# Per-sequence state updates: a four-block masked value tile with row-sliced contraction in both mixers

A Trainium2 kernel in raw Bass, reviewed for correctness before it was run.

## The reference

~~~python
import math
import jax, jax.numpy as jnp
from jax import lax
import numpy as np
D_MODEL = 2048
BATCH = 1
SEQ = 512
DEPTH = 1
DEC_BATCH = 8
DEC_SEQ = 8
PAST_LEN = 4096
PAGE_SIZE = 128
N_META = 16
MIX_WIDTH = D_MODEL
GDN_HEAD_DIM = 128
GDN_HEADS = (MIX_WIDTH // 2) // GDN_HEAD_DIM
GDN_KEY_W = GDN_HEADS * GDN_HEAD_DIM
GDN_VAL_W = GDN_HEADS * GDN_HEAD_DIM
HG_HEAD_DIM = 128
HG_EXPAND = 128
HG_HEADS = (MIX_WIDTH - GDN_VAL_W) // HG_HEAD_DIM
HG_KEY_W = HG_HEADS * HG_EXPAND
HG_VAL_W = HG_HEADS * HG_HEAD_DIM
CONV_W = 4
CHUNK = 64
D_FF = 4 * D_MODEL
EPS = 1e-6
SPLIT_SIZES = (GDN_KEY_W, GDN_KEY_W, GDN_VAL_W, GDN_VAL_W, GDN_HEADS, GDN_HEADS,
               HG_KEY_W, HG_KEY_W, HG_VAL_W, HG_VAL_W)
N_IN = 2 * GDN_KEY_W + 2 * GDN_VAL_W + 2 * GDN_HEADS + 2 * HG_KEY_W + 2 * HG_VAL_W
kernel_name = "hymba_gdn_hgrn2_decoder_step"
def rmsnorm(x, w):
    xf = x.astype(jnp.float32)
    y = xf * lax.rsqrt(jnp.mean(xf * xf, axis=-1, keepdims=True) + EPS)
    return (y * w.astype(jnp.float32)).astype(x.dtype)
def l2norm(x):
    return x * lax.rsqrt(jnp.sum(x * x, axis=-1, keepdims=True) + EPS)
def gated_head_norm(o, z, w):
    y = o * lax.rsqrt(jnp.mean(o * o, axis=-1, keepdims=True) + EPS)
    return y * w.astype(jnp.float32) * jax.nn.silu(z.astype(jnp.float32))
def causal_conv(u, buf, w):
    full = jnp.concatenate([buf.astype(u.dtype), u], axis=1)
    C = u.shape[-1]
    out = lax.conv_general_dilated(full, w.astype(u.dtype)[:, None, :], window_strides=(1,),
                                   padding='VALID', dimension_numbers=('NWC', 'WIO', 'NWC'),
                                   feature_group_count=C)
    return jax.nn.silu(out), full[:, -(CONV_W - 1):]
def _chunks(t, chunk):
    B, L = t.shape[:2]
    t = t.reshape((B, L // chunk, chunk) + t.shape[2:])
    perm = (1, 0, 3, 2) + tuple(range(4, t.ndim))
    return t.transpose(perm)
def _unchunk(t):
    n, B, H, C, V = t.shape
    return t.transpose(1, 0, 3, 2, 4).reshape(B, n * C, H, V)
def gdn_chunked(q, k, v, beta, g, S0, chunk):
    V = v.shape[-1]
    incl = jnp.tril(jnp.ones((chunk, chunk), bool))
    strict = jnp.tril(jnp.ones((chunk, chunk), bool), -1)
    eye = jnp.eye(chunk, dtype=jnp.float32)
    def step(S, xs):
        qc, kc, vc, bc, gc = xs
        b = jnp.cumsum(gc, axis=-1)
        diff = b[..., :, None] - b[..., None, :]
        decay = jnp.exp(jnp.where(incl, diff, -jnp.inf))
        kb = kc * bc[..., None]
        A = jnp.where(strict, jnp.einsum('bhtk,bhsk->bhts', kb, kc) * decay, 0.0)
        rhs = jnp.concatenate([vc * bc[..., None], kb * jnp.exp(b)[..., None]], axis=-1)
        sol = lax.linalg.triangular_solve(A + eye, rhs, left_side=True, lower=True,
                                          unit_diagonal=True)
        U, W = sol[..., :V], sol[..., V:]
        v_new = U - jnp.einsum('bhck,bhkv->bhcv', W, S)
        qk = jnp.einsum('bhtk,bhsk->bhts', qc, kc) * decay
        o = (jnp.einsum('bhck,bhkv->bhcv', qc * jnp.exp(b)[..., None], S)
             + jnp.einsum('bhts,bhsv->bhtv', qk, v_new))
        bl = b[..., -1:]
        S_new = (jnp.exp(bl)[..., None] * S
                 + jnp.einsum('bhck,bhcv->bhkv', kc * jnp.exp(bl - b)[..., None], v_new))
        return S_new, o
    xs = (_chunks(q, chunk), _chunks(k, chunk), _chunks(v, chunk),
          _chunks(beta, chunk), _chunks(g, chunk))
    S, o = lax.scan(step, S0, xs)
    return S, _unchunk(o)
def hgrn2_chunked(q, k, v, g, S0, chunk):
    incl = jnp.tril(jnp.ones((chunk, chunk), bool))[..., None]
    def step(S, xs):
        qc, kc, vc, gc = xs
        b = jnp.cumsum(gc, axis=-2)
        diff = b[..., :, None, :] - b[..., None, :, :]
        decay = jnp.exp(jnp.where(incl, diff, -jnp.inf))
        A = jnp.einsum('bhtk,bhsk,bhtsk->bhts', qc, kc, decay)
        o = (jnp.einsum('bhck,bhkv->bhcv', qc * jnp.exp(b), S)
             + jnp.einsum('bhts,bhsv->bhtv', A, vc))
        bl = b[..., -1:, :]
        S_new = (jnp.exp(bl[..., 0, :])[..., None] * S
                 + jnp.einsum('bhck,bhcv->bhkv', kc * jnp.exp(bl - b), vc))
        return S_new, o
    xs = (_chunks(q, chunk), _chunks(k, chunk), _chunks(v, chunk), _chunks(g, chunk))
    S, o = lax.scan(step, S0, xs)
    return S, _unchunk(o)
def token_mixer(h, conv_buf, s_gdn, s_hg, lb, w_in, conv_w, a_log, dt_bias,
                gdn_norm_w, hg_norm_w, w_out, segments):
    B, L, _ = h.shape
    f32 = jnp.float32
    proj = h @ w_in
    parts, off = [], 0
    for s in SPLIT_SIZES:
        parts.append(proj[..., off:off + s])
        off += s
    qg, kg, vg, zg, bg, ag, qh, fh, ih, zh = parts
    qkv, new_buf = causal_conv(jnp.concatenate([qg, kg, vg], axis=-1), conv_buf, conv_w)
    qkv = qkv.astype(f32)
    q = l2norm(qkv[..., :GDN_KEY_W].reshape(B, L, GDN_HEADS, GDN_HEAD_DIM)) * (GDN_HEAD_DIM ** -0.5)
    k = l2norm(qkv[..., GDN_KEY_W:2 * GDN_KEY_W].reshape(B, L, GDN_HEADS, GDN_HEAD_DIM))
    v = qkv[..., 2 * GDN_KEY_W:].reshape(B, L, GDN_HEADS, GDN_HEAD_DIM)
    beta = jax.nn.sigmoid(bg.astype(f32))
    g = -jnp.exp(a_log.astype(f32)) * jax.nn.softplus(ag.astype(f32) + dt_bias.astype(f32))
    fgate = lb + (1.0 - lb) * jax.nn.sigmoid(fh.astype(f32))
    gh = jnp.log(fgate).reshape(B, L, HG_HEADS, HG_EXPAND)
    kh = (1.0 - fgate).reshape(B, L, HG_HEADS, HG_EXPAND)
    qhh = qh.astype(f32).reshape(B, L, HG_HEADS, HG_EXPAND)
    vh = ih.astype(f32).reshape(B, L, HG_HEADS, HG_HEAD_DIM)
    s_gdn = s_gdn.astype(f32)
    s_hg = s_hg.astype(f32)
    og_list, oh_list, start = [], [], 0
    for length, chunk in segments:
        sl = slice(start, start + length)
        s_gdn, o1 = gdn_chunked(q[:, sl], k[:, sl], v[:, sl], beta[:, sl], g[:, sl], s_gdn, chunk)
        s_hg, o2 = hgrn2_chunked(qhh[:, sl], kh[:, sl], vh[:, sl], gh[:, sl], s_hg, chunk)
        og_list.append(o1)
        oh_list.append(o2)
        start += length
    og = gated_head_norm(jnp.concatenate(og_list, axis=1),
                         zg.reshape(B, L, GDN_HEADS, GDN_HEAD_DIM), gdn_norm_w)
    oh = gated_head_norm(jnp.concatenate(oh_list, axis=1),
                         zh.reshape(B, L, HG_HEADS, HG_HEAD_DIM), hg_norm_w)
    mix = jnp.concatenate([og.reshape(B, L, GDN_VAL_W), oh.reshape(B, L, HG_VAL_W)],
                          axis=-1).astype(h.dtype)
    return mix @ w_out, new_buf, s_gdn, s_hg
def run_trunk(x, conv_st, gdn_st, hg_st, segments, norm1_w, w_in, conv_w, a_log, dt_bias,
              gdn_norm_w, hgrn_lb, hgrn_norm_w, w_out, norm2_w, w_up, w_down, final_norm_w):
    p = jax.nn.softmax(hgrn_lb.astype(jnp.float32), axis=0)
    lb_all = jnp.cumsum(p, axis=0) - p[0]
    new_conv, new_gdn, new_hg = [], [], []
    for l in range(DEPTH):
        h = rmsnorm(x, norm1_w[l])
        mix, c, sg, sh = token_mixer(h, conv_st[l], gdn_st[l], hg_st[l], lb_all[l], w_in[l],
                                     conv_w[l], a_log[l], dt_bias[l], gdn_norm_w[l],
                                     hgrn_norm_w[l], w_out[l], segments)
        x = x + mix
        u = jax.nn.relu(rmsnorm(x, norm2_w[l]) @ w_up[l])
        x = x + (u * u) @ w_down[l]
        new_conv.append(c)
        new_gdn.append(sg)
        new_hg.append(sh)
    return (rmsnorm(x, final_norm_w), jnp.stack(new_conv), jnp.stack(new_gdn), jnp.stack(new_hg))
def setup_inputs(seed: int = 0) -> dict:
    key = jax.random.key(seed)
    ks = jax.random.split(key, 20)
    f32 = jnp.float32
    nrm = lambda k, shape, s: jax.random.normal(k, shape, f32) * s
    dt = jnp.exp(jax.random.uniform(ks[9], (DEPTH, GDN_HEADS), f32)
                 * (math.log(0.1) - math.log(0.001)) + math.log(0.001))
    return {
        "x_prompt": nrm(ks[0], (BATCH, SEQ, D_MODEL), 1.0),
        "x_sample": nrm(ks[1], (DEC_BATCH, DEC_SEQ, D_MODEL), 1.0),
        "state_gdn_conv": nrm(ks[2], (DEPTH, DEC_BATCH, CONV_W - 1, 3 * GDN_KEY_W), 1.0),
        "state_gdn": nrm(ks[3], (DEPTH, DEC_BATCH, GDN_HEADS, GDN_HEAD_DIM, GDN_HEAD_DIM), 0.1),
        "state_hgrn": nrm(ks[4], (DEPTH, DEC_BATCH, HG_HEADS, HG_EXPAND, HG_HEAD_DIM), 0.5),
        "meta_tokens": nrm(ks[5], (N_META, D_MODEL), 1.0),
        "norm1_w": 1.0 + nrm(ks[6], (DEPTH, D_MODEL), 0.02),
        "w_in": nrm(ks[7], (DEPTH, D_MODEL, N_IN), D_MODEL ** -0.5),
        "conv_w": nrm(ks[8], (DEPTH, CONV_W, 3 * GDN_KEY_W), 0.5),
        "a_log": jnp.log(jax.random.uniform(ks[10], (DEPTH, GDN_HEADS), f32, 1.0, 16.0)),
        "dt_bias": dt + jnp.log(-jnp.expm1(-dt)),
        "gdn_norm_w": 1.0 + nrm(ks[11], (DEPTH, GDN_HEAD_DIM), 0.02),
        "hgrn_lb": nrm(ks[12], (DEPTH, HG_KEY_W), 0.1),
        "hgrn_norm_w": 1.0 + nrm(ks[13], (DEPTH, HG_HEAD_DIM), 0.02),
        "w_out": nrm(ks[14], (DEPTH, MIX_WIDTH, D_MODEL), MIX_WIDTH ** -0.5),
        "norm2_w": 1.0 + nrm(ks[15], (DEPTH, D_MODEL), 0.02),
        "w_up": nrm(ks[16], (DEPTH, D_MODEL, D_FF), D_MODEL ** -0.5),
        "w_down": nrm(ks[17], (DEPTH, D_FF, D_MODEL), D_FF ** -0.5),
        "final_norm_w": 1.0 + nrm(ks[18], (D_MODEL,), 0.02),
    }
def reference(x_prompt, x_sample, state_gdn_conv, state_gdn, state_hgrn, meta_tokens, norm1_w,
              w_in, conv_w, a_log, dt_bias, gdn_norm_w, hgrn_lb, hgrn_norm_w, w_out, norm2_w,
              w_up, w_down, final_norm_w):
    B = x_prompt.shape[0]
    xp = jnp.concatenate([jnp.broadcast_to(meta_tokens.astype(x_prompt.dtype)[None],
                                           (B, N_META, D_MODEL)), x_prompt], axis=1)
    zc = jnp.zeros((DEPTH, B, CONV_W - 1, 3 * GDN_KEY_W), x_prompt.dtype)
    zg = jnp.zeros((DEPTH, B, GDN_HEADS, GDN_HEAD_DIM, GDN_HEAD_DIM), jnp.float32)
    zh = jnp.zeros((DEPTH, B, HG_HEADS, HG_EXPAND, HG_HEAD_DIM), jnp.float32)
    yp, pc, pg, ph = run_trunk(xp, zc, zg, zh, [(N_META, N_META), (SEQ, CHUNK)], norm1_w, w_in,
                               conv_w, a_log, dt_bias, gdn_norm_w, hgrn_lb, hgrn_norm_w, w_out,
                               norm2_w, w_up, w_down, final_norm_w)
    ys, sc, sg, sh = run_trunk(x_sample, state_gdn_conv, state_gdn, state_hgrn,
                               [(DEC_SEQ, DEC_SEQ)], norm1_w, w_in, conv_w, a_log, dt_bias,
                               gdn_norm_w, hgrn_lb, hgrn_norm_w, w_out, norm2_w, w_up, w_down,
                               final_norm_w)
    return (yp[:, N_META:], ys, pc.astype(x_prompt.dtype), pg.astype(state_gdn.dtype),
            ph.astype(state_hgrn.dtype), sc.astype(state_gdn_conv.dtype),
            sg.astype(state_gdn.dtype), sh.astype(state_hgrn.dtype))
_drawn_inputs = setup_inputs
def setup_inputs(seed=0):
    import zlib
    import numpy as np
    out = dict(_drawn_inputs(seed))
    spreads = {}
    factors = {'gdn_norm_w': 6.81, 'hgrn_norm_w': 6.804, 'norm2_w': 3.26, 'final_norm_w': 2.834}
    for name, (base, spread) in spreads.items():
        noise = np.random.default_rng([zlib.crc32(name.encode()), seed]).standard_normal(out[name].shape)
        drawn = base * np.exp(spread * noise) if base else spread * noise
        out[name] = __import__('jax').numpy.asarray(drawn.astype(out[name].dtype))
    for name, factor in factors.items():
        out[name] = (out[name] * factor).astype(out[name].dtype)
    return out
~~~

## The kernel before

This version passed the check below.

Parts that the change does not touch are left out, as marked.

~~~python
from contextlib import ExitStack
import concourse.bass as bass
from concourse import mybir
F32 = mybir.dt.float32
F32R = mybir.dt.float32r
U8 = mybir.dt.uint8
ALU = mybir.AluOpType
ACT = mybir.ActivationFunctionType
AX = mybir.AxisListType
P = 128
D = 2048
KT = D // P
SB, ST = 8, 8
NS, NM, NP_ = SB * ST, 16, 512
T0 = NS + NM
N = T0 + NP_
HALF = N // 2
NW = 5
HEADS = 8
N_IN = 8208
DFF = 4 * D
GK = HEADS * P
HG0 = 4 * GK + 2 * HEADS
TAPS = 4
PRE = TAPS - 1
USEQ = PRE + ST
UP0 = SB * USEQ
UW = UP0 + PRE + NM + NP_
CW = UW - PRE
UK = 8
RAW = 4
EPS = 1e-6
BIG = 1e18
LEVELS = [1, 2, 4, 8, 16, 32, 64]
TN = N - NM
TH = TN // 2
KP = KT // 2
FORMS = 7
UP_PAIRS = DFF // P // 2
CHUNKS = UP_PAIRS // KP
PAIRS = UP_PAIRS + CHUNKS * KP
BLOCKS = 6
IN_UNITS = 2 + 16 * HEADS
# ... lines 44 to 46 left out
K_ORDER = list(range(KT))
MIX_GROUPS = [(0, 4), (4, 7), (8, 12), (12, 15)]
UB = [0, 1, 2, 4, 5, 6, 7]
BLOCK_AT = [2, 3, 0, 1, 4, 5]
LATE_SPLITS = {"l2": (8,), "l4": (9,), "l8": (10,), "l16": (11,), "l32": (12,), "l64": (13,), "o": (14,), "out": (15,)}
SPLITS_HI = {"gates": (7,), **LATE_SPLITS}
SPLITS_LO = {"gates_b": (7,), **LATE_SPLITS}
EARLY = 8
EARLY_HI = {"turn_v": 0, "diag": 1, "l2": 2, "l8": 3, "l32": 4, "l64": 5, "o": 6}
EARLY_LO = {"turn_k": 0, "diag": 1, "l2": 2, "l8": 3, "l32": 4, "l64": 5, "o": 6}
FILL_TO = {"gates": 7, "turn_v": 13, "turn_k": 16, "diag": 20, "l1": 24, "l2": 29, "l4": 34, "l8": 39, "l16": 45, "l32": 51,
           "l64": 56, "o": 60, "out": 64, "st0": 71}
OUT_STEPS = ([(0, k) for k in range(KP - 1)] + [(1, k) for k in range(6)] + [(0, KP - 1)] + [(1, k) for k in range(6, KP)]
             + [(q, k) for q in range(2, EARLY) for k in range(KP)]
             + [(q, k) for q in range(EARLY, 2 * EARLY) for k in range(KP, KT)]
             + [(q, k) for q in range(2 * EARLY, EARLY + KT) for k in range(KT)])
PART_AT = [(0, 288), (11520, 288), (576, 288), (1152, 288), (10592, 288), (12200, 288), (12776, 288), (11168, 2184)]
F_ORDER = ([f"{i}_{k}" for k in range(KP - 1) for i in range(3)]
           + ["3a", "0_7", "1_7", "3b", "2_7", "4", "5a", "5b", "6"])
VEC_ROWS = 3 * KT + HEADS + 2
# ... lines 67 to 82 left out
STEPS = PAIRS - UP_PAIRS
FIRST_FORMS = len(F_ORDER) + FORMS
# ... lines 85 to 88 left out
    return 2 if p >= UP_PAIRS and p - UP_PAIRS + KP > UP_PAIRS else 1
def block_count(n):
    return 16 * sum(block_loads(m) for m in range(n % BLOCKS, n + 1, BLOCKS))
def step_forms(t, group):
    return FIRST_FORMS + 2 * (t - 1) + 1 + group
def w0(c):
    return 0 if c == 0 else T0 + P * (c - 1)
def wn(c):
    return T0 if c == 0 else P
MASK_STEPS = 5 + 2 + 4 + 5 + 4 + 1 + len(LEVELS) * (3 + NW) + NW
def settle(eng, spare, steps, name, h):
    i = steps.names.index(name)
    if i or not isinstance(h, int) or h:
        eng.wait_ge(steps.sem, h * steps.n + i)
    steps.done(eng.tensor_tensor(spare[:, 0:1], spare[:, 1:2], spare[:, 1:2], ALU.add), name)
class Steps:
    def __init__(self, sem, names):
        self.sem, self.names, self.n = sem, list(names), len(names)
        self.next = 0
        assert len(set(self.names)) == self.n
    def done(self, ins, name):
        assert self.names[self.next % self.n] == name, (self.names[self.next % self.n], name)
# ... lines 111 to 114 left out
def spread(stages, first, last):
    n = len(stages)
    return {s: first + (i * (last - first)) // max(n - 1, 1) for i, s in enumerate(stages)}
INV = [b for b in LEVELS if b > 1]
T_STEPS = [f"{s}{b}" for b in INV[:-1] for s in ("p", "tp", "t")]
GDN_STAGES = {"gates": 0, "conv_out": 4, "norms": 15, "rows": 16, "scores": 20, "turn_v": 22, "turn_k": 23, "ws0": 23,
              "turn_r0": 24,
              **spread(["t1"] + T_STEPS + ["p64", "tp64", "vn0", "st0"]
                       + [f"{s}_{c}" for c in range(1, NW) for s in ("ws", "vn", "st")], 25, 57),
              "stb": 58, "out": 61}
HG_STAGES = {"gates": 0, "conv_in": 5, "gates_b": 8, "turn_v": 10, "turn_k": 18, "stw": 20, "diag": 22,
             **spread([f"l{b}" for b in LEVELS] + ["o", "out", "st0"], 24, 58)}
START_PE = ["conv_rows", "vec_rows"] + [f"turn{k}" for k in range(KT)] + ["rstd", "cols"]
START_ACT = ["ln", "exp", "a", "lb", "b_exp", "b_ln", "b_sig", "s_exp", "s_ln", "e_exp"]
START_DVE = ["params", "ssq0"] + [f"x{k}" for k in range(KT)] + ["ssum", "diag", "rstd", "lb0", "lb1", "lb2", "lb3",
             "one_lb", "dt", "clamp", "abs", "soft", "g", "b", "e_arg", "cols"]
GDN_PE = (["conv_in", "conv_out", "norms", "scores", "turn_v", "turn_k", "ws0", "turn_r0", "t1"] + T_STEPS
          + ["p64", "tp64", "vn0", "o0", "st0"] + [f"{s}_{c}" for c in range(1, NW) for s in ("ws", "vn", "st", "o")]
          + ["stb", "out"])
GDN_ACT = (["exp", "ln", "sig", "conv_out", "zexp", "zln", "zsig", "decay", "square", "eb", "rln", "rexp", "vt", "r0", "t1"] + [f"{s}{b}" for b in INV[:-1] for s in ("p", "t")] + ["p64", "vn0"]
           + [f"{s}_{c}" for c in range(1, NW) for s in ("vn", "o")] + ["osq", "oln", "oexp"])
GDN_DVE = (["conv_in", "conv_0", "conv_1", "conv_2", "last", "diff", "clamp", "zclamp", "qkv", "zs", "dm", "vb", "kn",
            "kb", "qn", "keb", "qe", "at", "qkd", "tt0", "tt1", "kd", "o0s", "r0"] + ["t2", "t4", "t8", "sb_scale", "t16", "t32"]
           + ["tt64", "vx0", "vx", "sc_0", "o0"] + [f"{s}_{c}" for c in range(1, NW) for s in ("r", "sc")]
           + ["sb", "y1", "y"])
GDN_POOL = [f"x{b}" for b in INV]
HG_PE = ["turn_v", "turn_k", "stw", "diag"] + [f"l{b}" for b in LEVELS] + ["o0", "o", "out", "st0"]
HG_ACT = (["exp", "zexp", "ln", "lnlb", "sig", "zln", "zsig", "eb", "kdexp", "vt"] + [f"e{b}" for b in LEVELS]
          + ["o0", "o", "osq", "oln", "oexp"])
LEVEL_DVE = [s for i, b in enumerate(LEVELS[1:]) for s in ([f"a{LEVELS[i]}", f"q{b}", f"kk{b}"] + ([f"arg{2 * b}"] if b < 64 else []))]
HG_DVE = (["clamp", "zclamp", "g", "b", "k0", "k", "kdarg", "kd", "arg1", "vx", "kdt", "q1", "arg2", "sc_0"]
          + [f"sc_{c}" for c in range(1, NW)] + ["diag", "qe", "zs"] + LEVEL_DVE + ["a64"]
          + ["y1", "y", "sb_scale", "sb"])
HG_POOL = ["zero"]
def hymba_kernel(nc, io):
    ctx = ExitStack()
    with ctx:
        def sb(name, shape, dt=F32, stack=ctx):
            return stack.enter_context(nc.sbuf_tensor(name, shape, dt))
        def sem(name):
            return ctx.enter_context(nc.semaphore(name))
        xT_dram = nc.dram_tensor("xT_scratch", [D, N], F32, kind="Internal").ap().rearrange("(k p) n -> p k n", p=P)
        mix_dram = nc.dram_tensor("mix_scratch", [D, N], F32, kind="Internal").ap().rearrange("(k p) n -> p k n", p=P)
        rows_dram = nc.dram_tensor("rows_scratch", [2, HEADS, N], F32, kind="Internal").ap()
        u_dram = nc.dram_tensor("u_forms", [UP_PAIRS, FORMS + 1, P, TH], F32, kind="Internal").ap()
        x1_dram = nc.dram_tensor("x1_scratch", [KP, P, 4, TH], F32, kind="Internal").ap()
# ... lines 161 to 188 left out
        with ExitStack() as s:
# ... lines 190 to 201 left out
            lb = sb("lb", [P, HEADS], stack=s)
            one_lb = sb("one_lb", [P, HEADS], stack=s)
            lb_tmp = sb("lb_tmp", [P, 2, HEADS], stack=s)
            conv_w = sb("conv_w_t", [P, TAPS, 3, HEADS], stack=s)
            hist_in = sb("hist_in", [3 * SB * PRE, P], stack=s)
            masks = sb("masks", [P, len(LEVELS), P], stack=s)
            pmask = sb("pmask", [P, len(LEVELS), NW * 64], U8, stack=s)
            imask = sb("imask", [P, NW, P], U8, stack=s)
            causal = sb("causal", [P, NW, P], stack=s)
            seq_rows = sb("seq_rows", [P, SB + 1], stack=s)
            run = sb("run", [P, N], stack=s)
            dt_bias = sb("dt_bias_c", [16, 1], stack=s)
            a_exp = sb("a_exp", [16, 1], stack=s)
        top = [0]
        def at(*shape):
            n = 1
            for d in shape:
                n *= d
            v = tmp[:, top[0]:top[0] + n]
            top[0] += n
            assert top[0] <= 12200
            return v if len(shape) == 1 else v.rearrange("p (a b) -> p a b", a=shape[0])
        conv = at(3, CW)
        gate = at(3, CW)
        qkv = at(3, N)
        rs = at(2, N)
        aT, qkd, xl, tm, tT = (at(NW, P) for _ in range(5))
        pc = at(NW, 64)
        vbt = at(4, P)
        kdt = at(NW, P)
        r0T, r, vn = at(P), at(P), at(P)
        sc = at(2, P)
        decay = tm
        gze = xl.rearrange("p a b -> p (a b)")[:, 0:N]
        conv_f = conv.rearrange("p a b -> p (a b)")
        gate_f = gate.rearrange("p a b -> p (a b)")
        eb, qe = (conv_f[:, i * N:i * N + N] for i in range(1, 3))
        qe_keb = tmp[:, 2 * N:2 * N + 2 * 3 * CW].rearrange("p (a n) -> p a n", a=2)
        kb, vb, keb = (gate_f[:, i * N:i * N + N] for i in range(3))
        vx = gate_f[:, 0:(SB + 1) * P].rearrange("p (a b) -> p a b", a=SB + 1)
        beta_row, b_row = (t.rearrange("p a b -> p (a b)")[:, 0:N] for t in (kdt, tT))
        go = qkv[:, 0, :]
        top[0] = 3 * CW
        hl, hb, hk = (at(N) for _ in range(3))
        hvx = at(SB + 1, P)
        heb, hkd, h_arg, hkk, hqe = (at(N) for _ in range(5))
        hqq = at(HALF)
        hvt, hkdt, ha, hsc = (at(NW, P) for _ in range(4))
        bag, bag1, bag2 = (conv_f[0:16, i * N:i * N + N] for i in range(3))
        def early_part(m):
            o, step = PART_AT[m]
            return part_mem[:, o:o + 2 * step].rearrange("p (a n) -> p a n", a=2)[:, :, 0:TH]
        with ExitStack() as s:
            xfin = sb("xfin", [P, KP - 1, 4, TH], stack=s)
# ... lines 256 to 291 left out
        main = [ctx.enter_context(nc.psum_tensor(f"main{i}", [P, 2, 512], F32)) for i in range(2)]
        mx = ctx.enter_context(nc.psum_tensor("mx", [P, 4, 512], F32))
# ... lines 294 to 386 left out
        def _(sp):
            xs, xm, xp = io["x_sample"].rearrange("b t d -> (b t) d"), io["meta_tokens"], io["x_prompt"][0]
            def load_x(q):
                cols = slice(512 * q, 512 * q + 512)
                sp.dma_start(x_tok[0:NS, 0, cols], xs[:, cols]).then_inc(s_x[q], 16)
                sp.dma_start(x_tok[NS:T0, 0, cols], xm[:, cols]).then_inc(s_x[q], 16)
                sp.dma_start(x_tok[:, 1:NW, cols], xp[:, cols].rearrange("(c p) d -> p c d", p=P)).then_inc(s_x[q], 16)
            def load(src, unit, ring):
# ... lines 395 to 421 left out
            def mix_load(i):
                k0, k1 = MIX_GROUPS[i]
                sp.dma_start(raw[:, k0:k1, 0:NS], mix_dram[:, k0:k1, 0:NS]).then_inc(s_mixin[i], 16)
                sp.dma_start(raw[:, k0:k1, NS:TN], mix_dram[:, k0:k1, T0:N]).then_inc(s_mixin[i], 16)
            def early_residual(m):
                part_ = early_part(m)
                done = s_res[0 if m < 2 else 1]
                sp.dma_start(part_[:, 0, 0:NS], xT_dram[:, m, 0:NS]).then_inc(done, 16)
                sp.dma_start(part_[:, 0, NS:TH], xT_dram[:, m, T0:NM + TH]).then_inc(done, 16)
                sp.dma_start(part_[:, 1, :], xT_dram[:, m, NM + TH:N]).then_inc(done, 16)
            mix_load(0)
# ... lines 433 to 457 left out
            for i, (k0, k1) in enumerate(((4, 5), (5, KP))):
                for j in range(2):
                    rows = slice(2 * k0 + j, 2 * k1 + j - 1, 2)
                    sp.dma_start(x1_half(j, 0)[:, k0:k1, 0:NS], xT_dram[:, rows, 0:NS]).then_inc(s_xT[i], 16)
                    sp.dma_start(x1_half(j, 0)[:, k0:k1, NS:TH], xT_dram[:, rows, T0:NM + TH]).then_inc(s_xT[i], 16)
                    sp.dma_start(x1_half(j, 1)[:, k0:k1, :], xT_dram[:, rows, NM + TH:N]).then_inc(s_xT[i], 16)
            for v in range(11, 2 * KT):
# ... lines 465 to 527 left out
        def _(pool):
            step = [0]
            def built(ins):
                step[0] += 1
                ins.then_inc(s_mask, 1)
                pool.wait_ge(s_mask, step[0])
            def keep(ap, pattern, base, mult, op=ALU.is_ge, fill=0.0):
                built(pool.affine_select(out=ap, in_=ap, compare_op=op, fill=fill, base=base, pattern=pattern,
                                         channel_multiplier=mult))
# ... lines 537 to 546 left out
            built(pool.memset(ident[:, :], 0.0))
            keep(ident[:, :], [[-1, P]], 0, 1, ALU.not_equal, 1.0)
            built(pool.memset(ones[:, :], 1.0))
            built(pool.memset(eps[:, :], EPS))
# ... lines 551 to 563 left out
            built(pool.memset(seq(run)[:, :, 0:1], 0.0))
            built(pool.memset(run[:, NS:NS + 1], 0.0))
            built(pool.memset(run[:, T0:N].rearrange("p (c t) -> p c t", c=4)[:, :, 0:1], 0.0))
            built(pool.memset(causal[:, :, :], 1.0))
            keep(causal[:, :, :], [[0, NW], [1, P]], 0, -1)
            keep(causal[:, 0, 0:NS].rearrange("p (b t) -> p b t", b=SB), [[-ST, SB], [0, ST]], 0, 1)
            keep(causal[:, 0, NS:T0], [[0, NM]], -NS, 1)
            built(pool.memset(causal[:, 0, T0:P], 0.0))
            built(pool.memset(seq_rows[:, :], 1.0))
            keep(seq_rows[:, :], [[-ST, SB + 1]], 0, 1)
            keep(seq_rows[:, 0:SB], [[ST, SB]], ST - 1, -1)
            keep(seq_rows[:, SB:SB + 1], [[0, 1]], T0 - 1, -1)
            def spill(q):
                cdve.wait(pool, f"x{4 * q + 3}", 0)
                pool.dma_start(xT_dram[:, 4 * q:4 * q + 4, :], xT[:, 4 * q:4 * q + 4, :]).then_inc(s_spill[q // 2], 16)
            built(pool.memset(masks[:, :, :], 0.0))
            for i, b in enumerate(LEVELS):
                right = masks[:, i, :].rearrange("p (n t b) -> p n t b", t=2, b=b)[:, :, 1, :]
                built(pool.memset(right, 1.0))
                keep(right, [[-2 * b, 64 // b], [0, b]], 0, 1)
                keep(right, [[2 * b, 64 // b], [0, b]], b - 1, -1)
                for c in range(NW):
                    built(pool.tensor_copy(pmask[:, i, 64 * c:64 * c + 64].rearrange("p (n b) -> p n b", b=b), right))
                if i in (3, 4, 5):
                    spill(i - 3)
            for c in range(NW):
                built(pool.tensor_copy(imask[:, c, :], ident[:, :]))
            assert step[0] == MASK_STEPS, step[0]
            spill(3)
            pool.wait_ge(s_spill[0], 32)
# ... lines 594 to 621 left out
            def gdn_side(h, first):
# ... lines 623 to 625 left out
                pool.dma_start(cols(hist_p, h), hist_out[3 * SB * PRE:, :]).then_inc(s_hist_out, 16)
                gdve.wait(pool, "at", h)
                for b in INV:
                    if b == 2:
# ... lines 630 to 640 left out
                settle(pool, pool_spare[:, 0:2], gset, "sc", h)
                pool.dma_start(state1_of("gdn_prompt", h), sc[:, 0, :]).then_inc(s_gsc_out, 16)
                if isinstance(h, int) and h == HEADS - 1:
                    return
# ... lines 645 to 739 left out
        def _(pe):
            mm = pe.matmul
            def ktile(out, ring, k, kx, first, last_, width=HALF):
# ... lines 743 to 748 left out
                return ins
            def unit(u_, ring, tile, tile_no, kx0, first, last_, after=None):
                pe.wait_ge(s_lo, u_ + 1)
                if first and not (isinstance(tile_no, int) and tile_no < 2):
# ... lines 753 to 814 left out
            def gdn(stage, h, first):
                W = lambda steps, name: steps.wait(pe, name, h)
# ... lines 817 to 846 left out
                elif stage == "ws0":
# ... lines 848 to 850 left out
                    for b in range(SB):
                        ins = mm(both[:, :, ST * b:ST * b + ST], state[:, b, :], qe_keb[:, :, ST * b:ST * b + ST],
                                 start=True, stop=True)
                    gpe.done(ins, "ws0")
# ... lines 855 to 899 left out
                        ins = mm(bank(1, 64 * c, 64, 64), pc[:, c, :], tT[:, c, 64:P], start=True, stop=True)
                    gpe.done(ins, "tp64")
                elif stage == "vn0":
                    W(gact, "t32")
                    W(gdve, "tt64")
                    gpe.done(mm(bank(1, 384, P), tT[:, 0, :], r, start=True, stop=True), "vn0")
                elif stage == "st0":
                    W(gact, "vn0")
                    gpe.done(mm(bank(3, 0, T0), vn, qkd[:, 0, 0:T0], start=True, stop=True), "o0")
                    W(gdve, "vx0")
                    gpe.done(mm(bank(2, 0, P), kdt[:, 0, :], vx[:, SB, :], start=True, stop=True), "st0")
                elif stage == "stb":
                    W(gdve, "vx")
                    W(gdve, "sc_4")
                    W(gact, "vn_4")
                    for i in range(2):
                        ins = mm(bank(i, 0, 512), kdt[:, 0, :], vx[:, 4 * i:4 * i + 4, :], start=True, stop=True)
                    gpe.done(ins, "stb")
                elif stage[:2] == "ws":
                    c = int(stage[3:])
                    W(gdve, f"sc_{c - 1}")
                    gpe.done(mm(bank(0, P * (c - 1), P), win(keb, c), sc[:, (c - 1) % 2, :], start=True, stop=True), stage)
                elif stage[:2] == "vn":
                    c = int(stage[3:])
                    W(gdve, f"r_{c}")
                    gpe.done(mm(bank(1, P * (c - 1), P), tT[:, c, :], r, start=True, stop=True), stage)
                elif stage[:3] == "st_":
                    c = int(stage[3:])
                    W(gact, f"vn_{c}")
                    gpe.done(mm(bank(2, P * (c - 1), P), kdt[:, c, :], vn, start=True, stop=True), stage)
                    if c == 1:
                        W(gdve, "o0")
                    mm(bank(3, P * (c - 1), P), sc[:, (c - 1) % 2, :], win(qe, c), start=True, stop=False)
                    gpe.done(mm(bank(3, P * (c - 1), P), vn, qkd[:, c, :], start=False, stop=True), f"o_{c}")
                else:
                    assert stage == "out"
# ... lines 936 to 938 left out
            def hg(stage, h, next_first):
                W = lambda steps, name: steps.wait(pe, name, h)
                if stage == "conv_in":
                    if next_first is not None:
                        conv_in(next_first, False)
                elif stage in ("gates", "gates_b"):
# ... lines 945 to 948 left out
                elif stage == "turn_k":
                    W(hdve, "kd")
                    if next_first is not None:
                        gdve.wait(pe, "conv_in", next_first)
                    hpe.done(turns(2, lambda c: win(hkd, c), range(NW)), "turn_k")
                elif stage == "stw":
                    W(hdve, "kdt")
                    W(hdve, "vx")
                    W(hact, "vt")
                    mm(bank(0, 0, P), hkdt[:, 0, :], hvx[:, SB, :], start=True, stop=True)
                    for c in range(1, NW):
                        ins = mm(mxf[:, P * c:P * c + P], hkdt[:, c, :], hvt[:, c, :], start=True, stop=True)
                    hpe.done(ins, "stw")
                elif stage == "diag":
                    for c in range(NW):
                        ins = mm(mxf[:, 1024 + P * c:1024 + P * c + P], win(hk, c), win(hq, c), start=True, stop=True)
                    hpe.done(ins, "diag")
                elif stage[0] == "l":
                    b = int(stage[1:])
                    i = LEVELS.index(b)
                    W(hdve, f"kk{b}" if i else "q1")
                    W(hdve, "sc_4" if i < 2 else f"a{LEVELS[i - 2]}")
                    n_ = 64 if b == 64 else P
                    for c in t_levels(b):
# ... lines 973 to 975 left out
                elif stage == "o":
# ... lines 977 to 979 left out
                    for b in range(SB):
                        mm(bank(2, ST * b, ST), hstate[:, b, :], hqe[:, ST * b:ST * b + ST], start=b == 0,
                           stop=False, skip_group_check=True)
                    ins = mm(bank(2, 0, T0), hvt[:, 0, :], ha[:, 0, 0:T0], start=False, stop=True, skip_group_check=True)
                    hpe.done(ins, "o0")
                    for c in range(1, NW):
                        mm(bank(3, P * (c - 1), P), hvt[:, c, :], ha[:, c, :], start=True, stop=False)
                        ins = mm(bank(3, P * (c - 1), P), hsc[:, c - 1, :], win(hqe, c), start=False, stop=True)
                    hpe.done(ins, "o")
                elif stage == "st0":
                    for i in range(2):
                        ins = mm(bank(i, 0, 512), hkdt[:, 0, :], hvx[:, 4 * i:4 * i + 4, :], start=True, stop=True)
                    hpe.done(ins, "st0")
                else:
                    assert stage == "out"
                    W(hact, "osq")
                    hpe.done(token_sums(2, h_arg), "out")
            def conv_in(h, first):
                pe.wait_ge(s_hist, h * 16 + 16)
                if not first:
                    gdve.wait(pe, "sc_4", h - 1)
# ... lines 1001 to 1044 left out
            for st in HG_STAGES:
                hg(st, HEADS - 1, None)
                while filled < FILL_TO.get(st, 0):
                    out_tile(*next(early))
# ... lines 1049 to 1067 left out
            def product_waits(p, i):
# ... lines 1069 to 1083 left out
                if p == UP_PAIRS:
                    pe.wait_ge(s_flo, len(F_ORDER) + i + 1)
                if p == 0 and i >= 3:
                    pe.wait_ge(s_flo, form_no({3: "3b", 4: "4", 5: "5b", 6: "6"}[i]))
# ... lines 1088 to 1135 left out
        def _(act):
            A = act.activation
# ... lines 1138 to 1194 left out
            def gdn(stage, h, first):
                W = lambda steps, name: steps.wait(act, name, h)
# ... lines 1197 to 1267 left out
            def rows_load(h):
                for i, row in enumerate((beta_row, b_row)):
                    act.dma_start(row, rows_dram[i, h:h + 1, :].to_broadcast([P, N])).then_inc(s_rows, 16)
            def decays(b, h):
                hdve.wait(act, f"arg{b}", h)
                v = level(h_arg, b)[:, :, 1, :] if b == 1 else h_arg[:, (0 if b < 8 else NS if b == 8 else T0):N]
                hact.done(A(v, v, ACT.Exp), f"e{b}")
            def hg(stage, h):
                W = lambda steps, name: steps.wait(act, name, h)
# ... lines 1277 to 1322 left out
            def split_hi(n):
                k = K_ORDER[n]
                if k in (7, 15):
                    src = go if k == 7 else ho
                    (gdve if k == 7 else hdve).wait(act, "y", HEADS - 1)
                    A(h_hi[:, k, 0:NS], src[:, 0:NS], ACT.Copy)
                    A(h_hi[:, k, NS:TN], src[:, T0:N], ACT.Copy).then_inc(s_k_hi, 1)
                else:
                    g = [i for i, (k0, k1) in enumerate(MIX_GROUPS) if k0 <= k < k1][0]
# ... lines 1332 to 1558 left out
        def _(dve):
            dve.memset(dve_spare[:, :], 0.0)
            TT, TS, STT = dve.tensor_tensor, dve.tensor_scalar, dve.scalar_tensor_tensor
            def lo(u_, ring, base=None):
                dve.wait_ge(s_hi, u_ + 1)
                TT(w_lo[:, ring % 2], w_raw[:, ring], w_hi[:, ring % 2].bitcast(F32), ALU.subtract).then_inc(s_lo, 1)
            def k_lo(src, k, n_, scale=None):
                dve.wait_ge(s_k_hi, n_ + 1)
                if scale is None:
# ... lines 1568 to 1664 left out
            def gdn(stage, h, first):
                W = lambda steps, name: steps.wait(dve, name, h)
                done = gdve.done
                if stage == "gates":
# ... lines 1669 to 1679 left out
                    W(gact, "sig")
                    s_in = lambda a, j: a[:, j, 0:UP0].rearrange("p (b t) -> p b t", b=SB)[:, :, 0:ST]
                    for j in range(3):
                        TT(seq(qkv[:, j, :]), s_in(conv, j), s_in(gate, j), ALU.mult)
# ... lines 1684 to 1702 left out
                elif stage == "scores":
                    W(gpe, "scores")
                    W(gdve, "dm")
                    done(TT(aT, wins(0), decay, ALU.mult), "at")
                    done(TT(qkd, wins(2), decay, ALU.mult), "qkd")
                    W(gdve, "at")
                    done(TT(tT, aT, masks[:, 0:1, :].to_broadcast([P, NW, P]), ALU.mult), "tt0")
                    W(gdve, "tt0")
                    done(TT(tT, ident[:, :].unsqueeze(1).to_broadcast([P, NW, P]), tT, ALU.subtract), "tt1")
                elif stage == "turn_k":
                    W(gpe, "turn_k")
                    e = e_col[:, :, h + HEADS:h + HEADS + 1] if isinstance(h, int) else e_col[:, :, bass.ds(h + HEADS, 1)]
                    done(TT(kdt, wins(2), e.to_broadcast([P, NW, P]), ALU.mult), "kd")
                elif stage == "ws0":
                    W(gpe, "ws0")
# ... lines 1718 to 1720 left out
                elif stage[:2] == "tp" and stage != "tp64":
# ... lines 1722 to 1727 left out
                    if b == 8:
                        W(gpe, "ws0")
                        last_ = seq(eb)[:, :, ST - 1:ST].to_broadcast([P, SB, P])
                        done(TT(state[:, :, :], state[:, :, :], last_, ALU.mult), "sb_scale")
                elif stage == "tp64":
                    W(gpe, "tp64")
                    o = tT[0:64, 1:, 64:P]
                    done(TT(o, o, wins(1, NW, 64)[0:64, 1:, :], ALU.subtract), "tt64")
                elif stage == "vn0":
                    W(gact, "vn0")
                    W(gpe, "scores")
                    done(TS(vx[:, SB, :], vn, seq_rows[:, SB:SB + 1], None, ALU.mult), "vx0")
                    done(TT(vx[:, 0:SB, :], vn.unsqueeze(1).to_broadcast([P, SB, P]),
                            seq_rows[:, 0:SB].unsqueeze(2).to_broadcast([P, SB, P]), ALU.mult), "vx")
                elif stage == "st0":
                    W(gpe, "st0")
                    if not first:
                        dve.wait_ge(s_gsc_out, h * 16)
                    done(dve.tensor_copy(sc[:, 0, :], bank(2, 0, P)), "sc_0")
                    dve.tensor_copy(go[:, NS:T0], bank(3, NS, NM))
                    done(TT(go[:, 0:NS], go[:, 0:NS], bank(3, 0, NS), ALU.add), "o0")
                elif stage == "stb":
                    W(gpe, "stb")
# ... lines 1751 to 1756 left out
                elif stage[:3] == "st_":
# ... lines 1758 to 1760 left out
                    end = w0(c) + P - 1
                    done(STT(sc[:, c % 2, :], sc[:, (c - 1) % 2, :], eb[:, end:end + 1], bank(2, P * (c - 1), P),
                             ALU.mult, ALU.add), f"sc_{c}")
                elif stage == "out":
# ... lines 1765 to 1769 left out
            def level_arg(i, h):
                b = LEVELS[i]
                if i:
                    hdve.wait(dve, "q1" if i == 1 else f"kk{LEVELS[i - 1]}", h)
                v, o = level(hb, b), level(h_arg, b)
                ref = v[:, :, 0, b - 1:b].to_broadcast([P, v.shape[1], b])
                if i:
                    TT(o[:, :, 0, :], ref, v[:, :, 0, :], ALU.subtract)
                hdve.done(TT(o[:, :, 1, :], v[:, :, 1, :], ref, ALU.subtract), f"arg{b}")
            def level_ops(i, h):
                b = LEVELS[i]
                o = level(h_arg, b)
                hact.wait(dve, f"e{b}", h)
                if i:
                    hpe.wait(dve, f"l{LEVELS[i - 1]}", h)
                hdve.done(TT(compact(hqq, b), level(hq, b)[:, :, 1, :], o[:, :, 1, :], ALU.mult), f"q{b}")
                if i:
                    hdve.done(TT(level(hkk, b)[:, :, 0, :], level(hk, b)[:, :, 0, :], o[:, :, 0, :], ALU.mult), f"kk{b}")
                if i + 1 < len(LEVELS):
                    level_arg(i + 1, h)
            def take_level(i, h):
                b = LEVELS[i]
                W = lambda steps, name: steps.wait(dve, name, h)
                W(hpe, f"l{b}")
                W(hdve, f"a{LEVELS[i - 1]}" if i else "diag")
                settle(dve, dve_spare, dset, f"l{b}", h)
                if b == 64:
# ... lines 1797 to 1799 left out
                if b == 8:
                    m0 = NS // 2
                    dve.copy_predicated(ha[NS:T0, 0, NS + 8:T0], pmask[NS:T0, i, m0:m0 + 8],
                                        mx[NS:T0, i % 2, m0:m0 + 8])
                right = ha[:, c0:, :].rearrange("p c (n t b) -> p (c n) t b", t=2, b=b)[:, :, 1, :]
                msk = pmask[:, i, 64 * c0:NW * 64].rearrange("p (n b) -> p n b", b=b)
                dat = mx[:, i % 2, 64 * c0:NW * 64].rearrange("p (n b) -> p n b", b=b)
                hdve.done(dve.copy_predicated(right, msk, dat), f"a{b}")
            def hg(stage, h, nxt):
                W = lambda steps, name: steps.wait(dve, name, h)
                done = hdve.done
                if stage == "conv_in":
                    if nxt is not None:
                        history(nxt)
                elif stage == "gates":
                    W(hact, "exp")
                    done(TS(hf[:, :], hf[:, :], BIG, None, ALU.min), "clamp")
                    W(hact, "zexp")
                    done(TS(ho[:, :], ho[:, :], BIG, None, ALU.min), "zclamp")
                    W(hact, "lnlb")
                    W(hact, "sig")
                    done(TT(hl, hkd, hl, ALU.subtract), "g")
                    W(hdve, "g")
                    done(scan(hb, hl), "b")
                    done(TS(hk, hf[:, :], pick(one_lb, h), None, ALU.mult), "k0")
                    W(hdve, "k0")
                    done(TT(hk, hk, heb, ALU.mult), "k")
# ... lines 1827 to 1830 left out
                    W(hdve, "k")
                    done(TT(hkd, hkd, hk, ALU.mult), "kd")
                    level_arg(0, h)
                elif stage == "turn_v":
                    W(hact, "vt")
                    if nxt is not None:
                        dve.wait_ge(s_gmix, h * 16 + 16)
                    else:
                        dve.wait_ge(s_k_lo, KT + K_ORDER.index(7) + 1)
                    done(TT(hvx, hvt[:, 0:1, :].to_broadcast([P, SB + 1, P]),
                            seq_rows[:, :].unsqueeze(2).to_broadcast([P, SB + 1, P]), ALU.mult), "vx")
                elif stage == "turn_k":
                    W(hpe, "turn_k")
                    done(dve.tensor_copy(hkdt, wins(2)), "kdt")
                    level_ops(0, h)
                elif stage == "stw":
                    W(hpe, "stw")
                    done(dve.tensor_copy(hsc[:, 0, :], bank(0, 0, P)), "sc_0")
                    for c in range(1, NW):
                        W(hdve, f"sc_{c - 1}")
# ... lines 1851 to 1862 left out
                elif stage[0] == "l":
                    i = LEVELS.index(int(stage[1:]))
                    if i:
                        take_level(i - 1, h)
                        level_ops(i, h)
                    if i == len(LEVELS) - 1:
                        take_level(i, h)
                elif stage == "st0":
                    W(hpe, "o")
                    last_ = seq(heb)[:, :, ST - 1:ST]
                    done(TT(hstate[:, :, :], hstate[:, :, :], last_.to_broadcast([P, SB, P]), ALU.mult), "sb_scale")
                    W(hpe, "st0")
                    W(hdve, "sb_scale")
                    done(TT(hstate[:, :, :], hstate[:, :, :], wins(0, SB), ALU.add), "sb")
# ... lines 1877 to 1886 left out
            def save_last(h):
# ... lines 1888 to 1891 left out
                dve.tensor_copy(last[:, 0:n_, :].rearrange("p (b q) j -> p j b q", b=SB),
                                u[:, :, 0:UP0].rearrange("p j (b t) -> p j b t", b=SB)[:, :, :, ST:USEQ])
                gdve.done(dve.tensor_copy(last[:, n_:n_ + PRE, :].rearrange("p q j -> p j q"), u[:, :, UW - PRE:UW]), "last")
            def split_lo(n):
# ... lines 1896 to 1898 left out
                if k in (7, 15):
                    src = go if k == 7 else ho
                    TT(h_lo[:, k, 0:NS], src[:, 0:NS], h[:, 0:NS], ALU.subtract)
                    TT(h_lo[:, k, NS:TN], src[:, T0:N], h[:, NS:TN], ALU.subtract).then_inc(s_k_lo, 1)
                else:
                    TT(h_lo[:, k, 0:TN], h_lo[:, k, 0:TN].bitcast(F32), h, ALU.subtract).then_inc(s_k_lo, 1)
            def head(h, first):
                for j in range(16):
# ... lines 1907 to 1915 left out
                    if first and j == 0:
                        dve.wait_ge(s_mask, MASK_STEPS)
                    if j != 5:
                        lo(h * 16 + (3 + j), (3 + j) % RAW)
# ... lines 1920 to 2119 left out
            def chunk_lo(i, half):
                f_hi, f_lo = form(i)
                ks = slice(half * (KP // 2), (half + 1) * (KP // 2))
                dve.wait_ge(s_fhi, len(F_ORDER) + i + 1)
                ins = TT(f_lo[:, ks, :], f_lo[:, ks, :].bitcast(F32), f_hi[:, ks, :].bitcast(F32), ALU.subtract)
                if half:
# ... lines 2126 to 2200 left out
_INS = ["x_prompt", "x_sample", "state_gdn_conv", "state_gdn", "state_hgrn", "meta_tokens", "norm1_w", "w_in", "conv_w",
        "a_log", "dt_bias", "gdn_norm_w", "hgrn_lb", "hgrn_norm_w", "w_out", "norm2_w", "w_up", "w_down",
        "final_norm_w"]
_OUTS = [("y_prompt", (1, NP_, D)), ("y_sample", (SB, ST, D)), ("conv_prompt", (1, 1, PRE, 3 * GK)),
# ... lines 2205 to 2207 left out
def kernel(**inputs):
# ... lines 2209 to 2213 left out
    for name in _INS:
        a = _np.ascontiguousarray(inputs[name])
        arrays[f"in_{name}"] = a
        io[name] = nc.dram_tensor(f"in_{name}", a.shape, mybir.dt.from_np(a.dtype), kind="ExternalInput").ap()
    for name, shape in _OUTS:
        io[name] = nc.dram_tensor(f"out_{name}", shape, F32, kind="ExternalOutput").ap()
# ... lines 2220 to 2223 left out
~~~

## The change

The per-sequence state updates of both mixers used a nine-block masked copy of the first window's values, contracted over all 128 rows. The new version groups the 64 sample rows into two 32-row groups, so one four-block mask `seq_rows` serves both groups, and each matmul contracts only its own 32 rows. The meta-token update contracts rows `NS:T0` of the keys and values directly and needs no mask, so the `vx0` step goes away. This cuts the VectorE masking work and shrinks `vx` and `hvx` from nine blocks to four.

~~~diff
--- before.py
+++ after.py
@@ -30,8 +30,10 @@
 UK = 8
 RAW = 4
 EPS = 1e-6
 BIG = 1e18
+ROW = 32
+PER = ROW // ST
 LEVELS = [1, 2, 4, 8, 16, 32, 64]
 TN = N - NM
 TH = TN // 2
 KP = KT // 2
@@ -94,9 +96,9 @@
 def w0(c):
     return 0 if c == 0 else T0 + P * (c - 1)
 def wn(c):
     return T0 if c == 0 else P
-MASK_STEPS = 5 + 2 + 4 + 5 + 4 + 1 + len(LEVELS) * (3 + NW) + NW
+MASK_STEPS = 5 + 2 + 4 + 5 + 5 + 1 + len(LEVELS) * (3 + NW) + NW
 def settle(eng, spare, steps, name, h):
     i = steps.names.index(name)
     if i or not isinstance(h, int) or h:
         eng.wait_ge(steps.sem, h * steps.n + i)
@@ -134,9 +136,9 @@
 GDN_ACT = (["exp", "ln", "sig", "conv_out", "zexp", "zln", "zsig", "decay", "square", "eb", "rln", "rexp", "vt", "r0", "t1"] + [f"{s}{b}" for b in INV[:-1] for s in ("p", "t")] + ["p64", "vn0"]
            + [f"{s}_{c}" for c in range(1, NW) for s in ("vn", "o")] + ["osq", "oln", "oexp"])
 GDN_DVE = (["conv_in", "conv_0", "conv_1", "conv_2", "last", "diff", "clamp", "zclamp", "qkv", "zs", "dm", "vb", "kn",
             "kb", "qn", "keb", "qe", "at", "qkd", "tt0", "tt1", "kd", "o0s", "r0"] + ["t2", "t4", "t8", "sb_scale", "t16", "t32"]
-           + ["tt64", "vx0", "vx", "sc_0", "o0"] + [f"{s}_{c}" for c in range(1, NW) for s in ("r", "sc")]
+           + ["tt64", "vx", "sc_0", "o0"] + [f"{s}_{c}" for c in range(1, NW) for s in ("r", "sc")]
            + ["sb", "y1", "y"])
 GDN_POOL = [f"x{b}" for b in INV]
 HG_PE = ["turn_v", "turn_k", "stw", "diag"] + [f"l{b}" for b in LEVELS] + ["o0", "o", "out", "st0"]
 HG_ACT = (["exp", "zexp", "ln", "lnlb", "sig", "zln", "zsig", "eb", "kdexp", "vt"] + [f"e{b}" for b in LEVELS]
@@ -207,9 +209,9 @@
             masks = sb("masks", [P, len(LEVELS), P], stack=s)
             pmask = sb("pmask", [P, len(LEVELS), NW * 64], U8, stack=s)
             imask = sb("imask", [P, NW, P], U8, stack=s)
             causal = sb("causal", [P, NW, P], stack=s)
-            seq_rows = sb("seq_rows", [P, SB + 1], stack=s)
+            seq_rows = sb("seq_rows", [P, PER], stack=s)
             run = sb("run", [P, N], stack=s)
             dt_bias = sb("dt_bias_c", [16, 1], stack=s)
             a_exp = sb("a_exp", [16, 1], stack=s)
         top = [0]
@@ -237,14 +239,14 @@
         gate_f = gate.rearrange("p a b -> p (a b)")
         eb, qe = (conv_f[:, i * N:i * N + N] for i in range(1, 3))
         qe_keb = tmp[:, 2 * N:2 * N + 2 * 3 * CW].rearrange("p (a n) -> p a n", a=2)
         kb, vb, keb = (gate_f[:, i * N:i * N + N] for i in range(3))
-        vx = gate_f[:, 0:(SB + 1) * P].rearrange("p (a b) -> p a b", a=SB + 1)
+        vx = gate_f[:, 0:PER * P].rearrange("p (a b) -> p a b", a=PER)
         beta_row, b_row = (t.rearrange("p a b -> p (a b)")[:, 0:N] for t in (kdt, tT))
         go = qkv[:, 0, :]
         top[0] = 3 * CW
         hl, hb, hk = (at(N) for _ in range(3))
-        hvx = at(SB + 1, P)
+        hvx = at(PER, P)
         heb, hkd, h_arg, hkk, hqe = (at(N) for _ in range(5))
         hqq = at(HALF)
         hvt, hkdt, ha, hsc = (at(NW, P) for _ in range(4))
         bag, bag1, bag2 = (conv_f[0:16, i * N:i * N + N] for i in range(3))
@@ -569,11 +571,11 @@
             keep(causal[:, 0, 0:NS].rearrange("p (b t) -> p b t", b=SB), [[-ST, SB], [0, ST]], 0, 1)
             keep(causal[:, 0, NS:T0], [[0, NM]], -NS, 1)
             built(pool.memset(causal[:, 0, T0:P], 0.0))
             built(pool.memset(seq_rows[:, :], 1.0))
-            keep(seq_rows[:, :], [[-ST, SB + 1]], 0, 1)
-            keep(seq_rows[:, 0:SB], [[ST, SB]], ST - 1, -1)
-            keep(seq_rows[:, SB:SB + 1], [[0, 1]], T0 - 1, -1)
+            for o in range(0, NS, ROW):
+                keep(seq_rows[o:o + ROW, :], [[-ST, PER]], 0, 1)
+                keep(seq_rows[o:o + ROW, :], [[ST, PER]], ST - 1, -1)
             def spill(q):
                 cdve.wait(pool, f"x{4 * q + 3}", 0)
                 pool.dma_start(xT_dram[:, 4 * q:4 * q + 4, :], xT[:, 4 * q:4 * q + 4, :]).then_inc(s_spill[q // 2], 16)
             built(pool.memset(masks[:, :, :], 0.0))
@@ -905,16 +907,16 @@
                     gpe.done(mm(bank(1, 384, P), tT[:, 0, :], r, start=True, stop=True), "vn0")
                 elif stage == "st0":
                     W(gact, "vn0")
                     gpe.done(mm(bank(3, 0, T0), vn, qkd[:, 0, 0:T0], start=True, stop=True), "o0")
-                    W(gdve, "vx0")
-                    gpe.done(mm(bank(2, 0, P), kdt[:, 0, :], vx[:, SB, :], start=True, stop=True), "st0")
+                    gpe.done(mm(bank(2, 0, P), kdt[NS:T0, 0, :], vn[NS:T0, :], start=True, stop=True), "st0")
                 elif stage == "stb":
                     W(gdve, "vx")
                     W(gdve, "sc_4")
                     W(gact, "vn_4")
                     for i in range(2):
-                        ins = mm(bank(i, 0, 512), kdt[:, 0, :], vx[:, 4 * i:4 * i + 4, :], start=True, stop=True)
+                        rows = slice(ROW * i, ROW * i + ROW)
+                        ins = mm(bank(i, 0, 512), kdt[rows, 0, :], vx[rows, :, :], start=True, stop=True)
                     gpe.done(ins, "stb")
                 elif stage[:2] == "ws":
                     c = int(stage[3:])
                     W(gdve, f"sc_{c - 1}")
@@ -954,9 +956,9 @@
                 elif stage == "stw":
                     W(hdve, "kdt")
                     W(hdve, "vx")
                     W(hact, "vt")
-                    mm(bank(0, 0, P), hkdt[:, 0, :], hvx[:, SB, :], start=True, stop=True)
+                    mm(bank(0, 0, P), hkdt[NS:T0, 0, :], hvt[NS:T0, 0, :], start=True, stop=True)
                     for c in range(1, NW):
                         ins = mm(mxf[:, P * c:P * c + P], hkdt[:, c, :], hvt[:, c, :], start=True, stop=True)
                     hpe.done(ins, "stw")
                 elif stage == "diag":
@@ -987,9 +989,10 @@
                         ins = mm(bank(3, P * (c - 1), P), hsc[:, c - 1, :], win(hqe, c), start=False, stop=True)
                     hpe.done(ins, "o")
                 elif stage == "st0":
                     for i in range(2):
-                        ins = mm(bank(i, 0, 512), hkdt[:, 0, :], hvx[:, 4 * i:4 * i + 4, :], start=True, stop=True)
+                        rows = slice(ROW * i, ROW * i + ROW)
+                        ins = mm(bank(i, 0, 512), hkdt[rows, 0, :], hvx[rows, :, :], start=True, stop=True)
                     hpe.done(ins, "st0")
                 else:
                     assert stage == "out"
                     W(hact, "osq")
@@ -1735,11 +1738,10 @@
                     done(TT(o, o, wins(1, NW, 64)[0:64, 1:, :], ALU.subtract), "tt64")
                 elif stage == "vn0":
                     W(gact, "vn0")
                     W(gpe, "scores")
-                    done(TS(vx[:, SB, :], vn, seq_rows[:, SB:SB + 1], None, ALU.mult), "vx0")
-                    done(TT(vx[:, 0:SB, :], vn.unsqueeze(1).to_broadcast([P, SB, P]),
-                            seq_rows[:, 0:SB].unsqueeze(2).to_broadcast([P, SB, P]), ALU.mult), "vx")
+                    done(TT(vx[0:NS], vn[0:NS].unsqueeze(1).to_broadcast([NS, PER, P]),
+                            seq_rows[0:NS, :].unsqueeze(2).to_broadcast([NS, PER, P]), ALU.mult), "vx")
                 elif stage == "st0":
                     W(gpe, "st0")
                     if not first:
                         dve.wait_ge(s_gsc_out, h * 16)
@@ -1836,10 +1838,10 @@
                     if nxt is not None:
                         dve.wait_ge(s_gmix, h * 16 + 16)
                     else:
                         dve.wait_ge(s_k_lo, KT + K_ORDER.index(7) + 1)
-                    done(TT(hvx, hvt[:, 0:1, :].to_broadcast([P, SB + 1, P]),
-                            seq_rows[:, :].unsqueeze(2).to_broadcast([P, SB + 1, P]), ALU.mult), "vx")
+                    done(TT(hvx[0:NS], hvt[0:NS, 0:1, :].to_broadcast([NS, PER, P]),
+                            seq_rows[0:NS, :].unsqueeze(2).to_broadcast([NS, PER, P]), ALU.mult), "vx")
                 elif stage == "turn_k":
                     W(hpe, "turn_k")
                     done(dve.tensor_copy(hkdt, wins(2)), "kdt")
                     level_ops(0, h)
~~~

## The check

The check is the build for the chip, then a run in the instruction-level simulator with its race detector on. The run must end, and the outputs must be finite and agree with the reference within bounds. The ways it can end:

A. it passes
B. a data race: two accesses to the same memory (SBUF, PSUM or DRAM) that nothing orders, a PSUM bank conflict among them
C. a semaphore race: a wait that different increments can meet, or an increment or clear that is not ordered with a wait and can change what the wait sees
D. deadlock or hang: instructions wait on each other for ever, whether the build finds the cycle, the simulator stops, or the run times out
E. NaN or inf turns up in an output or on the way
F. wrong values: finite, but they differ from the reference by more than the check allows
G. a read of memory that was never written or still holds another tile's data, or an access out of bounds
H. the build refuses the kernel: no space, an operand or instruction that the hardware rules do not allow, or a check of the builder such as low-precision accumulation
I. the chip stops the program with an error

## The review, before the run

**Arithmetic.** `vx[p, j]` now keeps row p when p mod 32 lies in [8j, 8j+8). Rows 0–31 give sequences 0–3 in bank 0, and rows 32–63 give sequences 4–7 in bank 1. That matches the old `vx[:, 4*i:4*i+4, :]`. The meta update over rows 64–79 equals the old masked block. This assumes `affine_select` counts partitions from the start of its slice; if it counted absolutely, rows 32–63 would be masked to zero.

**Counts.** `seq_rows` takes one memset plus 2×2 selects, which is 5, and `MASK_STEPS` has 4→5. `vx0` leaves both `GDN_DVE` and the `done` calls, and the `Steps` counts follow the name list.

**Removed wait.** PE `st0` no longer waits for `vx0`. It waits for `gact` `vn0`, and stage `vn0` already waited for `tt64`, which is later than `kd`. So `kdt` and the earlier VectorE reads of PSUM bank 2 are covered.

**Reuse of `vn`.** ScalarE rewrites it after PE `vn_1`. That follows `st0` on PE and, through `r_1`, follows `vx` on VectorE. Safe.

**Row tiles.** Contractions start at partitions 0, 32 and 64, all legal positions. The two `stb` matmuls write different banks. In `stw`, the 16-row matmul shares bank 0 with full-height matmuls, which follow in order.

**Shapes.** `vx[0:NS]` and the broadcasts agree at [64, 4, 128]. Rows 64–127 of `vx` are never read.

**Scratch layout: least trust.** `hvx = at(PER, P)` sits in the middle of a bump allocator that overlays the GDN scratch. Shrinking it moves every later HG buffer down by 640 columns.

- CW = 616 and N = 592. `conv` is 0–1848, `gate` 1848–3696, and `go = qkv[:, 0, :]` is 3696–4288.
- HG starts at 1848: `hl` 1848–2440, `hb` to 3032, `hk` to 3624.
- Before, `hvx` was 3624–4776 and `heb` 4776–5368. Only `hvx` touched `go`.
- After, `hvx` is 3624–4136 and `heb` 4136–4728. `heb` now covers the last 152 columns of `go`.

The visible guard on `go` is on VectorE in `turn_v`, ahead of `hvx`: `dve.wait_ge(s_gmix, h * 16 + 16)`. It makes VectorE wait until the GDN output has left for `mix_dram`.

`heb` is first written earlier and by another engine. In `gates`, VectorE multiplies `TT(hk, hk, heb, ALU.mult)` once ScalarE's `sig` is done, so `sig` fills `heb` before `turn_v`. The wait through `clamp` would put `sig` after GDN's `y`, but not after the DMA that reads `go`. In the old layout no ScalarE gate buffer overlapped `go`, so ScalarE had no reason to wait on `s_gmix`. For heads 0–6 a ScalarE write and an in-flight DMA read of the same SBUF bytes are unordered.

In the last head, `split_lo(7)` runs at `gates_b` and reads `go` after `heb` has overwritten columns 440–591. That gives finite wrong values even where accesses are ordered, but only the final comparison would show it. The race detector should stop the run earlier.

`hsc` also moves, from 9952–10592 to 9312–9952, off `vbt` and onto `tT` and `pc`. If the last HG prompt state leaves by DMA from there, the next head's `tt0` could overwrite it if the wait placed for `vbt` stands only after `tt0`. That code is not shown.

**Remaining doubt.** ScalarE's HG gate code is left out and could contain a wait on `s_gmix`. Even then, the last head's split would read a clobbered `go`.

A 0.08, B 0.72, C 0.01, D 0.01, E 0.01, F 0.12, G 0.01, H 0.03, I 0.01

Forecast: B

## The result

The version failed with a data race.

~~~text
RaceCondition: Single-core race (core 0)
WRITE(tmp) without proper synchronization with prior op READ(tmp) that updates gdn_mix_stored to 16, but this WRITE only waited on gdn_mix_stored >= 0. The prior op is SDMA packets on SWDGE queue 0 (qPoolDynamic) engines 0,1,2,3,4,5,6,7,8,9,10,11,12,13,14,15 (#22 on engine 0).
Prior Instruction I-1335 :  PL DMACopy out=[dt.float32@mix_scratch_set:[[592, 128], [1, 592]]] in=[dt.float32@tmp_set+3696:[[12200, 128], [1, 592]]] queue=qPoolDynamic mode=Copy oob_is_err=True cce_op=AluOpType.bypass single_packet=False ant_dge_precooked=False  update:S[gdn_mix_stored]+=16
Current Instruction I-24718 : ACT Activation wait:S[hg_act]>=3 out=[dt.float32@tmp_set+4136:[[12200, 128], [1, 592]]] in=[dt.float32@tmp_set+1848:[[12200, 128], [1, 592]], 0, -1, 0] func=ActivationFunctionType.Exp  update:S[hg_act]++1
~~~

## The repair

A later version passed the same check. Against the failing version:

~~~diff
--- before.py
+++ after.py
@@ -239,19 +239,19 @@
         gate_f = gate.rearrange("p a b -> p (a b)")
         eb, qe = (conv_f[:, i * N:i * N + N] for i in range(1, 3))
         qe_keb = tmp[:, 2 * N:2 * N + 2 * 3 * CW].rearrange("p (a n) -> p a n", a=2)
         kb, vb, keb = (gate_f[:, i * N:i * N + N] for i in range(3))
         vx = gate_f[:, 0:PER * P].rearrange("p (a b) -> p a b", a=PER)
         beta_row, b_row = (t.rearrange("p a b -> p (a b)")[:, 0:N] for t in (kdt, tT))
         go = qkv[:, 0, :]
         top[0] = 3 * CW
         hl, hb, hk = (at(N) for _ in range(3))
-        hvx = at(PER, P)
+        hvx = at(SB + 1, P)[:, 0:PER, :]
         heb, hkd, h_arg, hkk, hqe = (at(N) for _ in range(5))
         hqq = at(HALF)
         hvt, hkdt, ha, hsc = (at(NW, P) for _ in range(4))
         bag, bag1, bag2 = (conv_f[0:16, i * N:i * N + N] for i in range(3))
         def early_part(m):
             o, step = PART_AT[m]
             return part_mem[:, o:o + 2 * step].rearrange("p (a n) -> p a n", a=2)[:, :, 0:TH]
         with ExitStack() as s:
             xfin = sb("xfin", [P, KP - 1, 4, TH], stack=s)
~~~

## Why

The cause is one line that was meant to save space: `hvx = at(PER, P)`, formerly `at(SB + 1, P)`. `at` is a bump allocator over `tmp`, so every HG buffer declared after `hvx` moves down by 5 × 128 = 640 columns. HG buffers share `tmp` with GDN buffers, so the distance to them was doing work.

**Arithmetic.** With N = 592 and CW = 616:

- `go = qkv[:, 0, :]` starts at 6 × 616 = 3696 and ends at 4288.
- HG starts at 3 × 616 = 1848. `hl`, `hb` and `hk` end at 3624.
- Old layout: `hvx` 3624–4776, `heb` 4776–5368. Only `hvx` met `go`.
- Failing layout: `hvx` 3624–4136, `heb` 4136–4728. `heb` covers `go` columns 440–591.

**The message.** The prior read is a Pool-queue DMA from `tmp_set+3696` into `mix_scratch`. That is `go` leaving, and it raises `gdn_mix_stored` to 16, its first increment, so this is the first head. The current write goes to `tmp_set+4136`, which is `heb`. It is an `Exp` of `tmp_set+1848` (`hl`) with scale −1, waiting for `hg_act >= 3`. The first three names in `HG_ACT` are `exp`, `zexp` and `ln`, and the `Exp` that fits after them is `sig`.

**The missing order.** The guard against the store is on VectorE, in `turn_v`: `dve.wait_ge(s_gmix, h * 16 + 16)`, just before `hvx` is written. In the old layout that covered the only HG buffer on top of `go`. `sig` runs on ScalarE in an earlier stage: VectorE's `gates` already waits for `sig` and reads `heb` in `TT(hk, hk, heb, ALU.mult)`. The tool reports that the write "only waited on gdn_mix_stored >= 0", so nothing known to ScalarE orders it after the store.

**The repair.** `hvx = at(SB + 1, P)[:, 0:PER, :]` reserves all 1152 columns again and uses the first 512. `heb` returns to 4776, past the end of `go` at 4288, and every later HG buffer returns to its old place. `hvx` still overlaps `go` on 3696–4136, where the `turn_v` wait guards it. This cures the fault: the bytes are no longer shared. It gives up the 640 columns in HG's layout. The masking, the row-sliced matmuls, the mask counts and the removal of `vx0` are unchanged in the version that passed, so they were not the fault.

**Another possible repair**, not run: make ScalarE wait for `s_gmix` before `sig`. That alone would not settle the last head, where `go` is read by the splits. `SPLITS_LO` puts split 7 at `gates_b`, after VectorE has waited for `sig`. If the splits run in the stage they are keyed to, `split_lo` would read a `go` already overwritten in columns 440–591.

**Not settled.** The run stopped at the first report, so whether heads 1–6 race, whether the last head gives wrong values, and whether the moved `hsc` conflicts with the next head's GDN buffers were not run in the failing layout. The repair undoes all of these moves.

## On a chip

Yes, it could do harm: ScalarE may overwrite columns 440–591 of `go` while the store is still reading them, so wrong values would go into `mix_dram`. The DMA page of the Trainium skill says only the full completion increment shows that a transfer is done, and the message shows that this write did not wait for it. Whether the two overlap in time on a chip was not run.

## The review in hindsight

The review named the cause and the right letter. The deciding step was to recompute the offsets after the shrunken `hvx` and find `heb` at 4136–4728 over the last 152 columns of `go`. It then compared where the existing guard sits, on VectorE in `turn_v`, with where `heb` is first written, on ScalarE before `sig` completes. The tool's offsets 3696 and 4136 and its `Exp` on ScalarE match that step exactly.

It left open a ScalarE wait on `s_gmix`; the message closes that with ">= 0". Its statement that heads 0–6 all race goes beyond the run, which shows one pair, in the first head. The `hsc` suspicion remains not run. A slight imprecision is that `hsc` was already partly on `pc` in the old layout, so only `tT` is new there. No step that decided the forecast was wrong.

## What to carry to other kernels

When a tile in a bump-allocated scratch area changes size, recompute the offset of every buffer declared after it and compare each with every other view of the same memory. A wait placed before one buffer's write orders what that engine does after it and what in turn waits for that; it does not order an earlier write, or one on another engine that nothing ties to it; when a neighbour slides onto the guarded bytes, check that its first writer, perhaps on another engine and in an earlier stage, has a wait of its own. If the layout is relied on for ordering, keep the reservation and slice it, as the version that passed does.
